# A change to a kernel

A Trainium2 kernel in raw Bass. Each change is traced through the code before it is run; then its result is given, and at the end why.

## The inputs

From the reference program:

~~~python
D_MODEL = 2048
BATCH = 1
SEQ = 512
DEPTH = 1
DEC_BATCH = 1
DEC_SEQ = 32
PAST_LEN = 512
CHUNK = 64
RMS_EPS = 1e-6
GDN_HEADS = 8
GDN_HEAD_DIM = 128
GDN_WIDTH = GDN_HEADS * GDN_HEAD_DIM
GDN_CONV = 4
GDN_CONV_DIM = 3 * GDN_WIDTH
DIFF_HEADS = 8
DIFF_HEAD_DIM = 64
DIFF_V_DIM = 2 * DIFF_HEAD_DIM
DIFF_QK_WIDTH = DIFF_HEADS * 2 * DIFF_HEAD_DIM
DIFF_WIDTH = DIFF_HEADS * DIFF_V_DIM
ATTN_BLOCK = 128
MEM_TOKENS = 256
MEM_HEADS = 4
MEM_HEAD_DIM = D_MODEL // MEM_HEADS
PEER_HEADS = 8
PEER_N_KEYS = 128
PEER_EXPERTS = PEER_N_KEYS * PEER_N_KEYS
PEER_TOPK = 16
PEER_QUERY_DIM = 256
PEER_HALF = PEER_QUERY_DIM // 2
PEER_BLOCK = 128
IN_SIZES = (GDN_CONV_DIM, GDN_WIDTH, GDN_HEADS, GDN_HEADS, DIFF_QK_WIDTH, DIFF_QK_WIDTH, DIFF_WIDTH, D_MODEL, D_MODEL)
IN_COLS = sum(IN_SIZES)
kernel_name = 'hybrid_stream_gdn_diffattn_peer_step'
~~~

The reference program's inputs, by name, type and shape:

~~~text
x_prompt: float32 [1, 512, 2048]
x_sample: float32 [1, 32, 2048]
cache_diff_k: float32 [1, 1, 512, 8, 128]
cache_diff_v: float32 [1, 1, 512, 8, 128]
state_gdn: float32 [1, 1, 8, 128, 128]
state_conv: float32 [1, 1, 3, 3072]
cache_mem_k: float32 [1, 1, 256, 4, 512]
cache_mem_v: float32 [1, 1, 256, 4, 512]
mem_prompt: float32 [1, 256, 2048]
norm_mix_g: float32 [1, 2048]
w_in: float32 [1, 2048, 11280]
gdn_conv_w: float32 [1, 4, 3072]
gdn_a_log: float32 [1, 8]
gdn_dt_bias: float32 [1, 8]
gdn_norm_g: float32 [1, 128]
diff_lambda_q1: float32 [1, 64]
diff_lambda_k1: float32 [1, 64]
diff_lambda_q2: float32 [1, 64]
diff_lambda_k2: float32 [1, 64]
diff_subln_g: float32 [1, 128]
w_branch_a: float32 [1, 1024, 2048]
w_branch_b: float32 [1, 1024, 2048]
w_out: float32 [1, 2048, 2048]
norm_cross_g: float32 [1, 2048]
norm_mem_g: float32 [1, 2048]
w_mq: float32 [1, 2048, 2048]
w_mk: float32 [1, 2048, 2048]
w_mv: float32 [1, 2048, 2048]
w_mo: float32 [1, 2048, 2048]
norm_ffn_g: float32 [1, 2048]
peer_w_q: float32 [1, 2048, 2048]
peer_sub_keys: float32 [1, 8, 2, 128, 128]
peer_u: float32 [1, 16384, 2048]
peer_v: float32 [1, 16384, 2048]
final_norm_g: float32 [2048]
~~~

## The kernel

This version passes the check below. Parts that the changes do not touch are left out, as marked.

~~~python
from contextlib import ExitStack
import numpy as np
import concourse.bass as bass
from concourse import mybir
F32 = mybir.dt.float32
F32R = mybir.dt.float32r
U32 = mybir.dt.uint32
ACT = mybir.ActivationFunctionType
ALU = mybir.AluOpType
AX = mybir.AxisListType
P = 128
D = 2048
KD = D // P
NP_, NS = 512, 32
NT = NP_ + NS
HN = NT // 2
MEM = 256
# ... lines 18 to 23 stand in the diff
MH, MD = 4, 512
EPS = 1e-6
NKEY = 128
TOPK = 16
QT = 5
R = 4
# ... lines 30 to 40 left out
N_FILL, F_GATE = T_MERGE - T_FILL, 24
F_TILE, F_HALF, F_SLOTS = 2 * KD, KD, 2
GDN_FILL = {"c_qb": 8, "c_kv": 16, "d_gu": 4, "d_a": 26, "d_r": (8, 7, 7, 7, 7), "a_x": 4, "d_rr": 9,
            "a_vn": 5, "a_o": 4}
ATT_FILL = {"vt": 6, "a": (10, 9, 11, 13, 13), "aT": (2, 2, 2, 5, 2), "obs": 5}
GDN_UNITS, ATT_UNITS = 128, 80
assert sum(GDN_FILL[k] for k in ("c_qb", "c_kv", "d_gu", "d_a", "d_rr", "a_vn", "a_o")) \
    + sum(GDN_FILL["d_r"]) + 5 * GDN_FILL["a_x"] == GDN_UNITS
assert ATT_FILL["vt"] + sum(ATT_FILL["a"]) + sum(ATT_FILL["aT"]) + ATT_FILL["obs"] == ATT_UNITS
assert GDN_UNITS * (NCH + 1) + ATT_UNITS * HEADS == N_FILL * F_TILE
# ... lines 51 to 56 left out
S_MEM, S_MIX, S_OAB = 0, 4, 4 + KD
S_M, S_H, S_OC = S_OAB + KD, S_OAB + 2 * KD, S_OAB + 3 * KD
S_BEFORE = S_OAB + 4 * KD
E_ROWS, E_V, E_END = 32, 16 + 128, 16 + 128 + 128
N_BLOCKS = NKEY // 8
ROW_B, ROW_C = 16, 24
# ... lines 63 to 69 stand in the diff
N_CONST = _n
SMALL = {}
_n = 0
for _name, _w in [("g_mix", KD), ("g_cross", KD), ("g_mem", KD), ("g_ffn", KD), ("g_final", KD),
                  ("g_gdn", 1), ("g_diff", 1), ("dt_bias", 1), ("a_log", 1), ("lambdas", 4 * 64),
                  ("conv_w", 3 * HEADS * 4), ("conv_state", 3 * HEADS * 3)]:
    SMALL[_name] = (_n, _w)
    _n += _w
N_SMALL = _n
def program(nc, t):
    with ExitStack() as ctx:
        def sem(name):
            return ctx.enter_context(nc.semaphore(name))
# ... lines 83 to 87 left out
        arena = ctx.enter_context(nc.sbuf_tensor("arena", [P, BIG + OAB_N], F32))
        TMP_N = 7744
        tmp = ctx.enter_context(nc.sbuf_tensor("tmp", [P, TMP_N], F32))
# ... lines 91 to 93 left out
        psum = ctx.enter_context(nc.psum_tensor("psum", [P, 8, 512], F32))
        def view(buf, start, *shape):
            n = int(np.prod(shape))
            v = buf[:, start:start + n]
            if len(shape) == 2:
                v = v.rearrange("p (a b) -> p a b", a=shape[0])
            if len(shape) == 3:
                v = v.rearrange("p (a b c) -> p a b c", a=shape[0], b=shape[1])
            return v, start + n
        def cst(name, rows=P):
            o, w = CONST[name]
            return const[0:rows, o:o + w]
        def sml(name):
# ... lines 107 to 113 stand in the diff
        X, _ = view(arena, 0, KD, NT)
        M, _ = view(arena, KD * NT, KD, NT)
        OA, _ = view(arena, BIG, HEADS, NPAD)
        OB, _ = view(arena, BIG + HEADS * NPAD, HEADS, NT)
        OC, _ = view(arena, KD * NT, KD, NT)
# ... lines 119 to 121 left out
        stage = [view(tmp, KD * MEM + 1024 * b, 2, 512)[0] for b in range(2)]
        wba, e = view(tmp, KD * MEM + 2048, KD, 64)
        assert e <= TMP_N - 2 * HN
# ... lines 125 to 137 left out
        root, _ = view(tmp, TMP_N - 2 * HN, 2, HN)
# ... lines 139 to 143 left out
        def norm_squares(act, src, dst):
            for c in range(4):
                nc.scalar.activation(dst[:, 4 * c:4 * c + 4, :], src[:, 4 * c:4 * c + 4, :],
                                     ACT.Square).then_inc(sq_ready, 1)
        def norm_root(act, name):
            act.wait_ge(ss_ready, SUMS[name])
            halves = norm_halves(name)
            nc.scalar.activation(root[:, 0:len(halves), 0:halves[0][1]],
                                 psum[:, 4:4 + len(halves), 0:halves[0][1]],
                                 ACT.Sqrt, bias=eps, scale=1.0 / D).then_inc(root_ready, 1)
# ... lines 154 to 181 left out
        def tile_root(act, name):
            act.wait_ge(ss_ready, SUMS[name])
            nc.scalar.activation(root, psum[:, 4:6, 0:HN], ACT.Sqrt, bias=eps, scale=1.0 / D).then_inc(root_ready, 1)
# ... lines 185 to 212 left out
        xp, e = view(tmp, 0, 3, 3 + NP_ + 3 + NS)
        yc, e = view(tmp, e, 3, NP_ + 3 + NS)
        cq, e = view(tmp, e, 2, NT)
        sqk, e = view(tmp, e, 2, NT)
        rqk = yc
        v_new, e = view(tmp, e, 1, NT)
        v_new = v_new[:, 0, :]
        AT_BG = 12 * HEADS * CH + CH + 16
        assert e <= AT_BG
        BG = tmp[0:64, AT_BG:AT_BG + NPAD]
        conv_out, e = view(tmp, AT_BG + NPAD, HEADS, 18)
        bgt = tmp[0:64, e:e + NPAD]
        assert e + NPAD <= TMP_N
        raw_ready, conv_done, qk_sq, qk_ss = sem("raw_ready"), sem("conv_done"), sem("qk_sq"), sem("qk_ss")
# ... lines 227 to 229 left out
        flat_H = H[:, :, :].rearrange("p a b -> p (a b)")
        chunk = [view(flat_H, 3 * HEADS * CH * b, 3 * HEADS, CH)[0] for b in range(2)]
        Sp, e = view(flat_H, 2 * 3 * HEADS * CH, HEADS, DH)
        AT_FILL_HI = 4 * NP_ + 3 * NT + NP_
        assert e <= AT_FILL_HI and AT_FILL_HI + 2 * D <= KD * NT
# ... lines 235 to 267 stand in the diff
        early, e = view(flat_H, e, 3, NT)
        assert e <= AT_FILL_HI
        late, e = view(flat_H, AT_FILL_HI, 3, NT)
        ndist_s, e = view(flat_H, e, 1, NT)
        rows = [early, late]
        vc, e = view(flat_H, e, 4, DH)
        sc, e = view(flat_H, e, 2, NT)
        pr, e = view(flat_H, e, 1, NT)
        assert e <= KD * NT
        vt, e = view(tmp, 0, QT, DH)
        aT, e = view(tmp, e, 4, P)
        ob, e = view(tmp, e, 1, NT)
        osq, e = view(tmp, e, 1, NT)
        ort, e = view(tmp, e, 2, HN)
        st, e = view(tmp, e, 1, 16)
        assert e <= AT_W
# ... lines 284 to 431 left out
        def _(sp):
# ... lines 433 to 500 left out
            for B in range(N_BLOCKS):
                for half in range(2):
                    for p in range(4):
                        m = 4 * B + p
                        side = half if B % 2 == 0 else 1 - half
                        cols = slice(side * D // 2, (side + 1) * D // 2)
# ... lines 507 to 518 left out
        def _(pool):
# ... lines 520 to 543 left out
            nc.gpsimd.memset(Sp, 0.0).then_inc(zeroed, 1)
            pool.dma_start(t["conv_state"], conv_out).then_inc(outs, 16)
            pool.wait_ge(s["d_s"], NCH)
            pool.dma_start(t["state_p"], Sp).then_inc(outs, 16)
            pool.wait_ge(outs, 32)
            pool.dma_start(Sp, t["state_in"]).then_inc(state_in, 16)
            pool.wait_ge(s["d_s"], NCH + 1)
            pool.dma_start(t["state_s"], Sp).then_inc(outs, 16)
            def rows_of(h):
                for j, src in enumerate((t["q_rows"], t["k_rows"], t["v_rows"])):
                    pool.dma_start(rows[h % 2][:, j, :], src[h]).then_inc(head_in[h % 2], 16)
# ... lines 555 to 638 left out
        def _(pe):
# ... lines 640 to 644 left out
            for g in range(4):
# ... lines 646 to 649 left out
                for kq in range(4):
# ... lines 651 to 654 left out
                    for k in range(4):
                        cols = slice(k * 512, (k + 1) * 512)
# ... lines 657 to 666 left out
            for n in range(KD):
# ... lines 668 to 671 left out
                for k in range(KD):
                    cols = slice(k * P, (k + 1) * P)
# ... lines 674 to 686 left out
            def first_tile(i, j):
# ... lines 688 to 690 left out
                for k in range(KD):
                    cols = slice(k * P, (k + 1) * P)
# ... lines 693 to 699 left out
            with pe.Fori(0, HEADS) as i:
# ... lines 701 to 703 left out
                for j in range(2):
                    for b in range(2):
                        mm = nc.tensor.matmul(aux[j][:, b, :], ones, sqk[:, j, b * HN:(b + 1) * HN],
# ... lines 707 to 709 left out
            def fill(u, units):
                for u in range(u, u + units):
# ... lines 712 to 718 left out
                    cols, tok = slice(k * P, (k + 1) * P), slice(b * HN, (b + 1) * HN)
                    w = hi_of(tile)[:, cols], e_lo[tile % R][:, cols]
                    for n, (a, x) in enumerate(((w[0], p_hi), (w[0], p_lo), (w[1], p_hi))):
# ... lines 722 to 725 left out
                return u + 1
            def gdn_block(c, u):
                one = c + 1
                cols = slice(c * CH, (c + 1) * CH)
                Qc, Kc, Vc = (chunk[c % 2][:, j * HEADS:(j + 1) * HEADS, :] for j in range(3))
# ... lines 731 to 805 stand in the diff
            for c in range(NCH + 1):
                u = gdn_block(c, u)
            pe.wait_ge(s["d_o"], NCH + 1)
            for h in range(HEADS):
                qh, kh, vh = (rows[h % 2][:, j, :] for j in range(3))
                pe.wait_ge(head_in[h % 2], 48 * (h // 2 + 1))
                for b in range(4):
                    nc.tensor.transpose(psum[:, 6, b * P:(b + 1) * P], vh[:, b * P:(b + 1) * P], ident)
                nc.tensor.transpose(psum[0:NS, 7, 0:P], vh[:, NP_:NT], ident).then_inc(at["pvt"], 1)
                u = fill(u, ATT_FILL["vt"])
                for q in range(QT):
# ... lines 817 to 823 left out
                    for m in range(2):
                        r = slice(64 * m, 64 * m + 64)
# ... lines 826 to 903 left out
            def memory_scores(h):
# ... lines 905 to 913 left out
                if h:
                    pe.wait_ge(ca["T"], 2 * h)
# ... lines 916 to 920 left out
            for h in range(MH):
# ... lines 922 to 935 left out
                pe.wait_ge(ca["T"], h * 2 + 2)
# ... lines 937 to 975 left out
            def row_tile(n, r, reg=None, per=0, rows=0):
                pe.wait_ge(w_split, upto(W_BEFORE + n + 1, reg, per))
                pe.wait_ge(hid_free, upto(r + 1, reg, rows))
# ... lines 979 to 983 left out
            def scores(j, reg):
# ... lines 985 to 987 left out
                for q in range(QT):
                    rows = P if q < 4 else NS
# ... lines 990 to 1033 left out
            def pair_tiles(m0, begins, ends, seg, reg=None):
                for p in range(4):
# ... lines 1036 to 1040 left out
                    for d in range(8):
                        if first:
                            pe.wait_ge(y_free, upto(8 * seg + d + 1, reg, 16))
                        for r in range(2):
                            cols = slice((r * 8 + d) * P, (r * 8 + d + 1) * P)
# ... lines 1046 to 1074 left out
            nc.tensor.matmul(psum[:, 4, 0:ND], ones, dense_sq, start=True, stop=True).then_inc(ss_ready, 1)
# ... lines 1076 to 1082 left out
        def _(act):
            act.wait_ge(consts_in, 32)
            act.wait_ge(mem_in, 16)
            def round_w(n, reg=None):
# ... lines 1087 to 1094 left out
                nc.scalar.activation(hi_of(n), ring[:, tile % R, :], ACT.Copy).then_inc(w_rounded, 1)
            def round_src(hi, src, n, k):
                nc.scalar.activation(hi[:, k, :], src[:, k, 0:NT], ACT.Copy).then_inc(src_rounded, 1)
# ... lines 1098 to 1108 left out
            nc.scalar.activation(lamb[:, 2:4], lamb[:, 0:2], ACT.Exp).then_inc(lam_step, 1)
# ... lines 1110 to 1136 left out
            nc.scalar.activation(halves(bgw[32:40, :]), ba[32:40], ACT.Relu, bias=dt).then_inc(ba_free, 1)
# ... lines 1138 to 1141 left out
            nc.scalar.activation(bgt[32:40, 0:NT], bgt[32:40, 0:NT], ACT.Ln, bias=1.0).then_inc(ba_parts, 1)
            state = sml("conv_state").rearrange("p (c n) -> p c n", n=3)
            act.wait_ge(zeroed, 1)
            def first_rows(i, last):
                for j in range(3):
# ... lines 1147 to 1157 left out
                    if j < 2:
# ... lines 1159 to 1163 left out
                        nc.scalar.activation(sqk[:, j, :], cq[:, j, :], ACT.Square).then_inc(qk_sq, 1)
# ... lines 1165 to 1169 left out
                for j in range(2):
                    sq = nc.scalar.activation(halves(rqk[:, j, 0:NT]), aux[j], ACT.Sqrt, bias=eps)
# ... lines 1172 to 1179 left out
            def serve(u, units):
                for half in range(u // F_HALF, (u + units) // F_HALF):
                    n, b, slot = half // 2, half % 2, half % F_SLOTS
                    cols = slice(b * HN, (b + 1) * HN)
                    if n < F_GATE:
                        dst = t[("q_rows", "k_rows", "v_rows")[n % 3]][n // 3][:, cols]
                    else:
                        dst = t["gate_in"][(n - F_GATE) // KD, (n - F_GATE) % KD][:, cols]
# ... lines 1188 to 1190 left out
                    nc.scalar.activation(fst[:, slot, :], psum[:, b, 0:HN], ACT.Copy,
                                         scale=0.125 if n < F_GATE and n % 3 == 0 else 1.0).then_inc(fill_free, 1)
                    act.wait_ge(fill_free, half + 1)
                    act.dma_start(dst, fst[:, slot, :]).then_inc(fill_out[slot], 16)
                    if b == 1 and n != F_GDN - 1:
                        round_w(T_FILL + n + 2)
                return u + units
            def gdn_block(c, dyn, u):
# ... lines 1199 to 1229 stand in the diff
            u = 0
            for c in range(NCH + 1):
                u = gdn_block(c, slice(c * CH, (c + 1) * CH), u)
            act.wait_ge(s["d_o"], NCH + 1)
            act.wait_ge(outs, 48)
            round_w(T_FILL + F_GDN + 1)
            for h in range(HEADS):
                act.wait_ge(at["pvt"], h + 1)
                nc.scalar.activation(vt[:, 0:4, :], psum[:, 6, :].rearrange("p (b n) -> p b n", b=4), ACT.Copy)
                nc.scalar.activation(vt[0:NS, 4, :], psum[0:NS, 7, 0:P], ACT.Copy).then_inc(at["vt"], 1)
                u = serve(u, ATT_FILL["vt"])
                for q in range(QT):
                    w = P * (q + 1) if q < 4 else NT
                    rows_q = P if q < 4 else NS
                    for m in range(2):
                        act.wait_ge(at["m"], h * 10 + (2 * q + m + 1))
                        nc.scalar.activation(sc[0:rows_q, m, 0:w], sc[0:rows_q, m, 0:w], ACT.Exp,
                                             bias=mx[0:rows_q, m:m + 1], accum_out=zz[0:rows_q, m:m + 1])\
# ... lines 1248 to 1250 left out
                    if q < 4:
                        nc.scalar.activation(aT[:, 0:q + 1, :],
                                             psum[:, 6, 0:w].rearrange("p (b n) -> p b n", n=P),
                                             ACT.Copy).then_inc(at["aT"], 1)
                    else:
                        nc.scalar.activation(aT[0:NS, 1, 0:NS], psum[0:NS, 6, P:P + NS], ACT.Copy)
                        nc.scalar.activation(aT[:, 0, :], psum[:, 6, 0:P], ACT.Copy).then_inc(at["aT"], 1)
                    u = serve(u, ATT_FILL["aT"][q])
                    if q == 3:
                        act.wait_ge(at["o"], h * 5 + 4)
                        act.wait_ge(at["done"], h)
                        nc.scalar.activation(ob[:, 0:NP_], psum[:, 7, :], ACT.Copy).then_inc(at["obs"], 1)
# ... lines 1263 to 1267 left out
                nc.scalar.activation(osq[:, NP_:NT], ob[:, NP_:NT], ACT.Square).then_inc(at["obs"], 1)
                u = serve(u, ATT_FILL["obs"])
                act.wait_ge(at["oss"], h + 1)
                nc.scalar.activation(ort, aux[0], ACT.Sqrt, bias=eps, scale=1.0 / DH).then_inc(at["rt"], 1)
            def round_e(n, reg=None, per=0):
# ... lines 1273 to 1280 left out
                nc.scalar.activation(hi_slot(n, reg), e_raw[n % R], ACT.Copy).then_inc(w_rounded, 1)
# ... lines 1282 to 1319 left out
            for h in range(MH):
                act.wait_ge(ca["pT"], h * 2 + 1)
                nc.scalar.activation(pmT, psum[:, 0:2, :], ACT.Copy).then_inc(ca["T"], 1)
                act.wait_ge(ca["pT"], h * 2 + 2)
                nc.scalar.activation(pmTs, psum[:, 6, 0:2 * NS].rearrange("p (b n) -> p b n", b=2),
                                     ACT.Copy).then_inc(ca["T"], 1)
# ... lines 1326 to 1351 left out
            def query_out(n, j, reg=None):
                act.wait_ge(e_end, upto(n + 1, reg, 4))
                nc.scalar.activation(halves(qps[:, j, :]), psum[:, 0:2, 0:HN], ACT.Copy).then_inc(q_free, 1)
                act.drain().then_inc(pk["qs"], 1)
            def row_out(n, r, reg=None, per=0, rows=0):
                act.wait_ge(e_end, upto(n + 1, reg, per))
                if reg is not None or r >= 2:
                    act.wait_ge(hid_out[r % 2], upto(16 * (r // 2), reg, 8 * rows))
# ... lines 1360 to 1376 left out
            for r in range(ROW_B, ROW_C):
                row_out(r + 16, r)
                round_e(r + 18)
                if r == ROW_C - 5:
                    act.wait_ge(pk["top"], 1)
                    nc.scalar.activation(best, best, ACT.Exp).then_inc(pk["gexp"], 1)
# ... lines 1383 to 1388 left out
            def gate_out(step):
# ... lines 1390 to 1394 left out
                nc.scalar.activation(dst, psum[:, 4 + step % 4, :].rearrange("p (n a) -> p n a", n=4),
                                     ACT.Copy).then_inc(pk["gfree"], 1)
                if k == 7:
                    act.drain().then_inc(pk["gev"], 1)
            def round_c(k):
# ... lines 1400 to 1402 left out
                nc.scalar.activation(c_hi[k % 2], hidv[k % 2], ACT.Copy).then_inc(c_rounded, 1)
# ... lines 1404 to 1414 left out
            def dense_square(n):
# ... lines 1416 to 1418 left out
                nc.scalar.activation(dense_rows[n % 3], Y[:, last_order(n), 0:ND], ACT.Square).then_inc(sq_tile, 1)
# ... lines 1420 to 1445 left out
        def _(dve):
# ... lines 1447 to 1453 left out
            nc.vector.tensor_reduce(lamb[:, 0:2], lm2, AX.X,
                                    ALU.add).then_inc(lam_step, 1)
# ... lines 1456 to 1468 left out
            def split_mem(c):
                dve.wait_ge(src_rounded, S_MEM + c + 1)
                nc.vector.tensor_tensor(hm_lo[:, 4 * c:4 * c + 4, :], memT[:, 4 * c:4 * c + 4, :],
                                        as_f32(hm_hi[:, 4 * c:4 * c + 4, :]), ALU.subtract).then_inc(src_split, 1)
# ... lines 1473 to 1512 left out
            def first_rows(i, last):
                at_w = T_GDN + (4 * i if last else 0)
                reg = None if last else i
                for j in range(3):
# ... lines 1517 to 1520 left out
                    for tap in range(1, 4):
                        dve.drain()
                        nc.vector.scalar_tensor_tensor(
                            out=yc[:, j, :], in0=xp[:, j, tap:tap + n],
                            scalar=cw[:, bass.ds(i * 12 + (4 * j + tap), 1)], in1=yc[:, j, :],
                            op0=ALU.mult, op1=ALU.add)
# ... lines 1527 to 1534 left out
                for j in range(2):
                    nc.vector.scalar_tensor_tensor(out=cq[:, j, :], in0=cq[:, j, :],
                                                   scalar=DH ** -0.5 if j == 0 else 1.0,
                                                   in1=rqk[:, j, 0:NT], op0=ALU.mult, op1=ALU.mult)
                dve.drain().then_inc(qk_done, 1)
                split_w(at_w + 5, reg)
# ... lines 1541 to 1605 stand in the diff
                if c == NCH:
# ... lines 1607 to 1613 stand in the diff
                dve.drain()
                nc.vector.tensor_tensor(oS, oS, rto, ALU.mult)
                dve.drain()
                nc.vector.scalar_tensor_tensor(out=OA[:, :, dyn], in0=oS, scalar=sml("g_gdn"), in1=OA[:, :, dyn],
                                               op0=ALU.mult, op1=ALU.mult)
                dve.drain().then_inc(s["d_o"], 1)
            dve.wait_ge(zeroed, 3)
            for c in range(NCH + 1):
                gdn_block(c, slice(c * CH, (c + 1) * CH))
            dve.wait_ge(at["dist_in"], 16)
            slopes = cst("slopes")
# ... lines 1625 to 1635 left out
            def attention_head(h):
                slope = slopes[:, h:h + 1]
                for q in range(QT):
                    w = P * (q + 1) if q < 4 else NT
                    rows = P if q < 4 else NS
# ... lines 1641 to 1664 left out
                    nc.vector.scalar_tensor_tensor(out=pr[0:rows, 0:w], in0=sc[0:rows, 1, 0:w],
                                                   scalar=rz[0:rows, 1:2], in1=sc[0:rows, 0, 0:w],
                                                   op0=ALU.mult, op1=ALU.add).then_inc(at["a"], 1)
# ... lines 1668 to 1694 left out
            def residual(d, first):
                dst = X[:, d, :].rearrange("p (h n) -> p h n", n=HN)
                dve.wait_ge(tile_done, done(first + d))
                nc.vector.tensor_tensor(dst, dst, acc[d % 2], ALU.add).then_inc(acc_free, 1)
# ... lines 1699 to 1759 left out
            def split_h(c):
                dve.wait_ge(src_rounded, S_BEFORE + c + 1)
                dve.wait_ge(pk["hTp"], c + 1)
                nc.vector.tensor_tensor(h_lo[:, 4 * c:4 * c + 4, :], H[:, 4 * c:4 * c + 4, :],
                                        as_f32(h_hi[:, 4 * c:4 * c + 4, :]), ALU.subtract).then_inc(src_split, 1)
# ... lines 1765 to 1786 left out
            def top_keys(i, step):
                half = step % 2
                bank = 4 + 2 * half
# ... lines 1790 to 1855 left out
            with dve.Fori(0, HEADS - 1) as i:
                cols = bass.ds(i * TOPK, TOPK)
# ... lines 1858 to 1867 left out
            cols = slice((HEADS - 1) * TOPK, HEADS * TOPK)
# ... lines 1869 to 1938 left out
            def tail_add(k):
                dve.wait_ge(v_picked[k % 4], 16 * (k // 4 + 1))
                if k == 0:
                    add = nc.vector.tensor_scalar(ytok, pick_v[0], coef_t[:, 0:1], None, ALU.mult)
                else:
                    add = nc.vector.scalar_tensor_tensor(out=ytok, in0=pick_v[k % 4], scalar=coef_t[:, k:k + 1],
                                                         in1=ytok, op0=ALU.mult, op1=ALU.add)
                dve.drain().then_inc(tail_sum, 1)
            def sums(seg):
                for d in range(8):
                    dst = Y[:, 8 * (seg % 2) + d, 0:ND]
                    dve.wait_ge(y_full, 8 * seg + d + 1)
                    nc.vector.tensor_tensor(dst, dst, psum[:, d, 0:ND], ALU.add).then_inc(y_free, 1)
# ... lines 1952 to 1995 left out
            for n, cols in enumerate((slice(0, ND), slice(ND, NT))):
                dve.wait_ge(root_ready, 5 + n)
                nc.vector.reciprocal(flat_root[:, cols], flat_root[:, cols])
# ... lines 1999 to 2006 left out
INPUTS = [("consts", (P, N_CONST)), ("small", (P, N_SMALL)), ("xT", (P, KD, NT)), ("memT", (P, KD, MEM)),
          ("w_ba", (P, KD, 64)), ("weights", (N_WEIGHTS, P, D)), ("uT", (NKEY, P, D)), ("u", (NKEY * P, D)),
          ("v", (NKEY, P, D)),
          ("sub_keys", (P, 2 * HEADS, NKEY)), ("state_in", (P, HEADS, DH)), ("ndist", (P, 4, NP_)),
          ("ndist_s", (NS, NT)), ("cache_k", (HEADS, P, NP_)), ("cache_v", (HEADS, P, 4, DH)),
          ("cmem_k", (KD, P, MEM)), ("cmem_v", (P, 2, D))]
OUTPUTS = [("y", (P, KD, NT)), ("k_rows", (HEADS, P, NT)), ("v_rows", (HEADS, P, NT)),
           ("mem_k", (KD, P, MEM)), ("mem_v", (P, 2, D)), ("state_p", (P, HEADS, DH)),
           ("state_s", (P, HEADS, DH)), ("conv_state", (P, HEADS, 18))]
def constants():
    c = np.zeros((P, N_CONST), np.float32)
    def put(name, a):
        o, w = CONST[name]
        a = np.asarray(a, np.float32)
        c[:a.shape[0], o:o + w] = a
# ... lines 2022 to 2033 stand in the diff
    q, k = np.arange(NP_)[:, None], np.arange(NP_)[None, :]
    dist = np.where(k // CH <= q // CH, -np.abs(q - k), -1e30).astype(np.float32)
    qs, ks = NP_ + np.arange(NS)[:, None], np.arange(NT)[None, :]
    dist_s = np.where(ks // CH <= qs // CH, -np.abs(qs - ks), -1e30).astype(np.float32)
    return c, np.ascontiguousarray(dist.reshape(4, P, NP_).transpose(1, 0, 2)), dist_s
# ... lines 2039 to 2041 left out
def chunked(w):
    return w.T.reshape(w.shape[1] // P, P, w.shape[0]).transpose(1, 0, 2)
def lay_out(i):
    w_in = i["w_in"][0]
    edges = np.cumsum([0, 3072, 1024, 8, 8, 1024, 1024, 1024, D, D])
# ... lines 2047 to 2049 left out
    stream = np.empty((N_WEIGHTS, P, D), np.float32)
# ... lines 2051 to 2055 left out
    for j, w in enumerate((dq_t, dk_t, dv_t)):
# ... lines 2057 to 2067 left out
    def put(name, v, rows=slice(0, P)):
        o, w = SMALL[name]
        small[rows, o:o + w] = v
# ... lines 2071 to 2124 left out
~~~

## The check

Each version is built for the chip and then run in the instruction-level simulator with its race detector on. The run must end, and the outputs must be finite and agree with the reference within bounds. A version can fail by a data race, a semaphore race, a deadlock, NaN or inf, wrong values, a read of memory that it has not written, or a refusal by the build. The simulator fills memory that was never written with NaN and refuses most reads of bytes that still belong to an earlier tile.

## Change 1, to the kernel above

~~~diff
--- before.py
+++ after.py
@@ -18,6 +18,8 @@
 HEADS = 8
 DH = 128
 CH = 64
+HP = HEADS // 2
+HALF = (slice(0, CH), slice(CH, 2 * CH))
 NCH = NP_ // CH
 NPAD = NP_ + CH
 LEVELS = 6
@@ -63,7 +65,7 @@
 ROW_D = ROW_C + 4 * NGT
 CONST = {}
 _n = 0
-for _name, _w in [("ident", P), ("ones", P), ("upper", CH), ("ge", CH), ("strict", CH), ("nstrict", CH),
+for _name, _w in [("ident", P), ("ones", P), ("upper", CH), ("eye", CH), ("strict", CH), ("nstrict", CH),
                   ("levels", LEVELS * CH), ("iota", P), ("eps", 2), ("slopes", HEADS)]:
     CONST[_name] = (_n, _w)
     _n += _w
@@ -107,7 +109,7 @@
             o, w = SMALL[name]
             return small[:, o:o + w]
         ident, ones, iota = cst("ident"), cst("ones"), cst("iota")
-        levels = cst("levels", CH).rearrange("p (l c) -> p l c", l=LEVELS)
+        levels = cst("levels").rearrange("p (l c) -> p l c", l=LEVELS)
         eps = cst("eps")[:, 0:1]
         acc = [psum[:, 2 * b:2 * b + 2, 0:HN] for b in range(2)]
         aux = [psum[:, 4 + 2 * b:6 + 2 * b, 0:HN] for b in range(2)]
@@ -235,33 +237,42 @@
         fst, e = view(tmp, TMP_N - 2 * HN, F_SLOTS, HN)
         assert e <= TMP_N
         e = BIG + HEADS * NPAD
-        Kt, e = view(arena, e, HEADS, DH)
-        Vt, e = view(arena, e, HEADS, DH)
-        VN, e = view(arena, e, HEADS, DH)
-        kd, e = view(arena, e, HEADS, DH)
+        Kt, e = view(arena, e, HP, DH)
+        Vt, e = view(arena, e, HP, DH)
+        VN, e = view(arena, e, HP, DH)
+        kd, e = view(arena, e, HP, DH)
         assert e <= BIG + OAB_N
         e = 0
         blk = {}
-        for name in ("gU", "Dd", "ET", "ES", "EG", "A", "Bl", "kg", "qd", "QKT", "R"):
+        for name in ("gU", "Dd", "ET", "ES", "A", "Bl", "QKT", "R", "T", "XS"):
+            blk[name], e = view(tmp, e, HP, CH)
+        for name in ("EG", "kg", "qd", "sqo", "oS", "rto"):
             blk[name], e = view(tmp, e, HEADS, CH)
-        Tt, e = view(tmp, e, HEADS, CH)
-        bg, e = tmp[0:64, e:e + CH], e + CH
-        gcol, e = tmp[0:64, e:e + 8], e + 8
-        ek, e = tmp[0:64, e:e + 8], e + 8
+        assert e <= AT_BG - CH - 2 * HP
+        e = AT_BG - CH - 2 * HP
+        bg, e = tmp[:, e:e + CH], e + CH
+        gcol, e = tmp[:, e:e + HP], e + HP
+        ek, e = tmp[:, e:e + HP], e + HP
         assert e <= AT_BG, e
-        gU, Dd, ET, ES, EG, A, Bl, kg, qd, QKT, Rt = (blk[n] for n in (
-            "gU", "Dd", "ET", "ES", "EG", "A", "Bl", "kg", "qd", "QKT", "R"))
-        XS, oS, sqo, rto = ES, ET, gU, Dd
+        gU, Dd, ET, ES, A, Bl, QKT, Rt, Tt, XS, EG, kg, qd, sqo, oS, rto = (blk[n] for n in (
+            "gU", "Dd", "ET", "ES", "A", "Bl", "QKT", "R", "T", "XS", "EG", "kg", "qd", "sqo", "oS", "rto"))
         names = ("p_bg d_gu p_kt p_vt a_kvt p_kk p_g d_dd a_exp d_a p_x a_x p_rt d_r p_ks d_rr "
                  "p_vn a_vn p_o p_s d_s a_o p_oss a_rto d_o").split()
         s = {n: sem("gdn_" + n) for n in names}
         state_in, qkv_out, chunk_in = sem("state_in"), sem("qkv_out"), [sem("chunk_in0"), sem("chunk_in1")]
         ROWS_OUT = 16 * 3
         bX, bG, bK, bQ = (psum[:, i, :] for i in range(2, 6))
-        def hc(ap, w=CH):
-            return ap.rearrange("p (h c) -> p h c", c=w)
-        def bW(rows):
-            return psum[0:rows, 6:8, :].rearrange("p b (h c) -> p (b h) c", c=DH)
+        def hc(ap):
+            return ap.rearrange("p (h c) -> p h c", c=CH)
+        def bW(n):
+            return psum[:, 6 + n, :].rearrange("p (h c) -> p h c", c=DH)
+        def left(bank):
+            return hc(bank[:, 0:HP * CH])
+        def right(bank):
+            return hc(bank[:, HP * CH:2 * HP * CH])
+        both = psum[:, 3:5, 0:HP * CH]
+        def by_half(ap):
+            return ap.rearrange("p (s h) c -> p s (h c)", s=2)
         e = 0
         ndist, e = view(flat_H, e, 4, NP_)
         kc, e = view(flat_H, e, 1, NP_)
@@ -731,75 +742,101 @@
                 u = fill(u, GDN_FILL["c_qb"])
                 if c == 0:
                     pe.wait_ge(ba_done, 1)
-                nc.tensor.transpose(bX[0:64, 0:64], BG[:, cols], ident[0:64, 0:64]).then_inc(s["p_bg"], 1)
+                for i, on in enumerate(HALF):
+                    mm = nc.tensor.matmul(bX[on, 0:CH], BG[:, cols], ident[0:CH, i * HP:i * HP + CH],
+                                          start=True, stop=True)
+                mm.then_inc(s["p_bg"], 1)
                 u = fill(u, GDN_FILL["c_kv"])
                 wait_first(chunk_in[c % 2], 16 * (c // 2 + 1))
                 if c:
                     pe.wait_ge(s["d_s"], c)
-                for h in range(HEADS):
-                    mm = nc.tensor.transpose(bW(CH)[:, h, :], Kc[:, h, :], ident)
+                for p in range(HP):
+                    for i, on in enumerate(HALF):
+                        mm = nc.tensor.matmul(bW(0)[on, p, :], Kc[:, i * HP + p, :], ident, start=True, stop=True)
                 mm.then_inc(s["p_kt"], 1)
-                for h in range(HEADS):
-                    nc.tensor.matmul(hc(bK)[0:CH, h, :], Kc[:, h, :], Kc[:, h, :], start=True, stop=True)
-                    mm = nc.tensor.matmul(hc(bQ)[0:CH, h, :], Kc[:, h, :], Qc[:, h, :], start=True, stop=True)
+                if c:
+                    pe.wait_ge(s["a_rto"], c)
+                for p in range(HP):
+                    for i, on in enumerate(HALF):
+                        k = Kc[:, i * HP + p, :]
+                        nc.tensor.matmul(left(bQ)[on, p, :], k, k, start=True, stop=True)
+                    for i, on in enumerate(HALF):
+                        mm = nc.tensor.matmul(right(bQ)[on, p, :], Kc[:, i * HP + p, :], Qc[:, i * HP + p, :],
+                                              start=True, stop=True)
                 mm.then_inc(s["p_kk"], 1)
-                pe.wait_ge(s["a_kvt"], c * 2 + 1)
-                for h in range(HEADS):
-                    mm = nc.tensor.transpose(bW(CH)[:, h, :], Vc[:, h, :], ident)
+                for p in range(HP):
+                    for i, on in enumerate(HALF):
+                        mm = nc.tensor.matmul(bW(1)[on, p, :], Vc[:, i * HP + p, :], ident, start=True, stop=True)
                 mm.then_inc(s["p_vt"], 1)
                 u = fill(u, GDN_FILL["d_gu"])
                 wait_first(s["d_gu"], one)
-                nc.tensor.matmul(bX[0:CH, 64:72], cst("upper", CH), bg[:, 32:40], start=True, stop=True)
-                nc.tensor.matmul(bG, ones[0:CH, :], gU[0:CH, :, :], start=True, stop=True)\
-                    .then_inc(s["p_g"], 1)
+                for on in HALF:
+                    nc.tensor.matmul(bX[on, CH:CH + HP], cst("upper")[on], bg[on, 32:32 + HP], start=True, stop=True)
+                for on in HALF:
+                    nc.tensor.matmul(right(bX)[on], ones[on, 0:CH], gU[on], start=True, stop=True)
+                for i, on in enumerate(HALF):
+                    for to in HALF:
+                        mm = nc.tensor.matmul(both[to, i, :], ones[on, 0:CH], gU[on], start=True, stop=True)
+                mm.then_inc(s["p_g"], 1)
                 u = fill(u, GDN_FILL["d_a"])
                 wait_first(s["d_a"], one)
-                for h in range(HEADS):
-                    mm = nc.tensor.matmul(hc(bX)[0:CH, h, :], Bl[0:CH, h, :], ident[0:CH, 0:CH],
-                                          start=True, stop=True)
+                for p in range(HP):
+                    for on in HALF:
+                        mm = nc.tensor.matmul(left(bX)[on, p, :], Bl[on, p, :], cst("eye")[on], start=True, stop=True)
                 mm.then_inc(s["p_x"], 1)
                 for lv in range(1, LEVELS):
                     u = fill(u, GDN_FILL["d_r"][lv - 1])
                     wait_first(s["d_r"], c * LEVELS + lv)
-                    for h in range(HEADS):
-                        mm = nc.tensor.matmul(hc(bX)[0:CH, h, :], Bl[0:CH, h, :], Rt[0:CH, h, :],
-                                              start=True, stop=True)
+                    for p in range(HP):
+                        for on in HALF:
+                            mm = nc.tensor.matmul(left(bX)[on, p, :], Bl[on, p, :], Rt[on, p, :],
+                                                  start=True, stop=True)
                     mm.then_inc(s["p_x"], 1)
                     u = fill(u, GDN_FILL["a_x"])
                     wait_first(s["a_x"], c * (LEVELS - 1) + lv)
-                    for h in range(HEADS):
-                        nc.tensor.matmul(hc(bG)[0:CH, h, :], Tt[0:CH, h, :], XS[0:CH, h, :],
-                                         start=True, stop=True)
-                    for h in range(HEADS):
-                        mm = nc.tensor.matmul(hc(bK)[0:CH, h, :], XS[0:CH, h, :], Tt[0:CH, h, :],
-                                              start=True, stop=True)
+                    for p in range(HP):
+                        for on in HALF:
+                            nc.tensor.matmul(left(bG)[on, p, :], Tt[on, p, :], XS[on, p, :], start=True, stop=True)
+                    for p in range(HP):
+                        for on in HALF:
+                            mm = nc.tensor.matmul(left(bK)[on, p, :], XS[on, p, :], Tt[on, p, :],
+                                                  start=True, stop=True)
                     mm.then_inc(s["p_rt"], 1)
                 pe.wait_ge(s["a_kvt"], c * 2 + 2)
                 if c == NCH:
                     pe.wait_ge(state_in, 16)
-                for h in range(HEADS):
-                    mm = nc.tensor.matmul(bW(CH)[:, h, :], kg[:, h, :], Sp[:, h, :], start=True, stop=True)
+                for p in range(HP):
+                    for i, on in enumerate(HALF):
+                        mm = nc.tensor.matmul(bW(0)[on, p, :], kg[:, i * HP + p, :], Sp[:, i * HP + p, :],
+                                              start=True, stop=True)
                 mm.then_inc(s["p_ks"], 1)
                 u = fill(u, GDN_FILL["d_rr"])
                 wait_first(s["d_rr"], one)
-                for h in range(HEADS):
-                    mm = nc.tensor.matmul(bW(CH)[:, h, :], Rt[0:CH, h, :], Vt[0:CH, h, :],
-                                          start=True, stop=True)
+                for p in range(HP):
+                    for on in HALF:
+                        mm = nc.tensor.matmul(bW(1)[on, p, :], Rt[on, p, :], Vt[on, p, :], start=True, stop=True)
                 mm.then_inc(s["p_vn"], 1)
                 u = fill(u, GDN_FILL["a_vn"])
                 wait_first(s["a_vn"], one)
-                for h in range(HEADS):
-                    nc.tensor.matmul(hc(bQ)[:, h, :], Sp[:, h, :], qd[:, h, :], start=True, stop=False)
-                    mm = nc.tensor.matmul(hc(bQ)[:, h, :], VN[0:CH, h, :], QKT[0:CH, h, :],
-                                          start=False, stop=True)
+                for p in range(HP):
+                    out = slice(p * CH, (p + 1) * CH)
+                    for i in range(2):
+                        for to in HALF:
+                            nc.tensor.matmul(both[to, i, out], Sp[:, i * HP + p, to], qd[:, i * HP + p, :],
+                                             start=True, stop=False)
+                    for i, on in enumerate(HALF):
+                        for to in HALF:
+                            mm = nc.tensor.matmul(both[to, i, out], VN[on, p, to], QKT[on, p, :],
+                                                  start=False, stop=True)
                 mm.then_inc(s["p_o"], 1)
-                for h in range(HEADS):
-                    mm = nc.tensor.matmul(bW(P)[:, h, :], kd[0:CH, h, :], VN[0:CH, h, :],
-                                          start=True, stop=True)
+                for p in range(HP):
+                    for i, on in enumerate(HALF):
+                        for to in HALF:
+                            mm = nc.tensor.matmul(bW(i)[to, p, :], kd[on, p, to], VN[on, p, :], start=True, stop=True)
                 mm.then_inc(s["p_s"], 1)
                 u = fill(u, GDN_FILL["a_o"])
                 pe.wait_ge(s["a_o"], one)
-                nc.tensor.matmul(bG, ones, sqo, start=True, stop=True).then_inc(s["p_oss"], 1)
+                nc.tensor.matmul(bQ, ones, sqo, start=True, stop=True).then_inc(s["p_oss"], 1)
                 return u
             pe.wait_ge(acc_free, freed(T_FILL + 1))
             u = 0
@@ -1199,31 +1236,31 @@
                 one = c + 1
                 u = serve(u, GDN_FILL["c_qb"] + GDN_FILL["c_kv"])
                 act.wait_ge(s["p_kt"], one)
-                nc.scalar.activation(Kt[0:CH], bW(CH), ACT.Copy).then_inc(s["a_kvt"], 1)
+                nc.scalar.activation(Kt, bW(0), ACT.Copy).then_inc(s["a_kvt"], 1)
                 act.wait_ge(s["p_vt"], one)
-                nc.scalar.activation(Vt[0:CH], bW(CH), ACT.Copy).then_inc(s["a_kvt"], 1)
+                nc.scalar.activation(Vt, bW(1), ACT.Copy).then_inc(s["a_kvt"], 1)
                 u = serve(u, GDN_FILL["d_gu"])
                 act.wait_ge(s["d_dd"], one)
-                nc.scalar.activation(ET[0:CH], ET[0:CH], ACT.Exp)
-                nc.scalar.activation(ES[0:CH], ES[0:CH], ACT.Exp)
-                nc.scalar.activation(ek.unsqueeze(2), Dd[0:CH, :, CH - 1:CH], ACT.Exp)
-                nc.scalar.activation(EG, hc(bG), ACT.Exp).then_inc(s["a_exp"], 1)
+                nc.scalar.activation(ET, ET, ACT.Exp)
+                nc.scalar.activation(ES, ES, ACT.Exp)
+                nc.scalar.activation(ek.unsqueeze(2), Dd[:, :, CH - 1:CH], ACT.Exp)
+                nc.scalar.activation(by_half(EG), both, ACT.Exp).then_inc(s["a_exp"], 1)
                 u = serve(u, GDN_FILL["d_a"])
                 for lv in range(1, LEVELS):
                     u = serve(u, GDN_FILL["d_r"][lv - 1])
                     act.wait_ge(s["p_x"], c * LEVELS + (lv + 1))
-                    nc.scalar.activation(XS[0:CH], hc(bX)[0:CH], ACT.Copy).then_inc(s["a_x"], 1)
+                    nc.scalar.activation(XS, left(bX), ACT.Copy).then_inc(s["a_x"], 1)
                     u = serve(u, GDN_FILL["a_x"])
                 u = serve(u, GDN_FILL["d_rr"])
                 act.wait_ge(s["p_vn"], one)
-                nc.scalar.activation(VN[0:CH], bW(CH), ACT.Copy).then_inc(s["a_vn"], 1)
+                nc.scalar.activation(VN, bW(1), ACT.Copy).then_inc(s["a_vn"], 1)
                 u = serve(u, GDN_FILL["a_vn"])
                 act.wait_ge(s["p_o"], one)
-                nc.scalar.activation(sqo, hc(bQ), ACT.Square).then_inc(s["a_o"], 1)
-                nc.scalar.activation(oS, hc(bQ), ACT.Copy)
+                nc.scalar.activation(by_half(sqo), both, ACT.Square).then_inc(s["a_o"], 1)
+                nc.scalar.activation(by_half(oS), both, ACT.Copy)
                 u = serve(u, GDN_FILL["a_o"])
                 act.wait_ge(s["p_oss"], one)
-                nc.scalar.activation(rto, hc(bG), ACT.Sqrt, bias=eps, scale=1.0 / DH).then_inc(s["a_rto"], 1)
+                nc.scalar.activation(rto, hc(bQ), ACT.Sqrt, bias=eps, scale=1.0 / DH).then_inc(s["a_rto"], 1)
                 return u
             act.wait_ge(ba_done, 1)
             act.wait_ge(qk_done, HEADS)
@@ -1541,65 +1578,64 @@
             with dve.Fori(0, HEADS - 1) as i:
                 first_rows(i, False)
             first_rows(HEADS - 1, True)
-            beta3 = bg[:, 0:HEADS].unsqueeze(2)
+            beta3 = bg[:, 0:HP].unsqueeze(2)
             def over_heads(mask):
-                return mask.unsqueeze(1).to_broadcast([CH, HEADS, CH])
+                return mask.unsqueeze(1).to_broadcast([P, HP, CH])
             def gdn_block(c, dyn):
                 one = c + 1
                 Qc, Kc = chunk[c % 2][:, 0:HEADS, :], chunk[c % 2][:, HEADS:2 * HEADS, :]
                 dve.wait_ge(s["p_bg"], one)
-                nc.vector.tensor_copy(bg, bX[0:CH, 0:CH])
-                dve.drain()
-                nc.vector.tensor_tensor(gU[0:CH], bg[:, 32:40].unsqueeze(2).to_broadcast([CH, HEADS, CH]),
-                                        over_heads(cst("upper", CH)), ALU.mult).then_inc(s["d_gu"], 1)
+                nc.vector.tensor_copy(bg, bX[:, 0:CH])
+                dve.drain()
+                nc.vector.tensor_tensor(gU, bg[:, 32:32 + HP].unsqueeze(2).to_broadcast([P, HP, CH]),
+                                        over_heads(cst("upper")), ALU.mult).then_inc(s["d_gu"], 1)
                 if c:
                     split_w(T_FILL + 4 * c + 1)
                 dve.wait_ge(s["p_g"], one)
-                nc.vector.tensor_copy(gcol, bX[0:CH, 64:72])
-                dve.drain()
-                nc.vector.tensor_tensor(Dd[0:CH], hc(bG)[0:CH],
-                                        gcol.unsqueeze(2).to_broadcast([CH, HEADS, CH]), ALU.subtract)
-                dve.drain()
-                nc.vector.tensor_tensor(ET[0:CH], Dd[0:CH], over_heads(cst("ge", CH)), ALU.mult)
-                nc.vector.tensor_tensor(ES[0:CH], Dd[0:CH], over_heads(cst("nstrict", CH)), ALU.mult)
+                nc.vector.tensor_copy(gcol, bX[:, CH:CH + HP])
+                dve.drain()
+                nc.vector.tensor_tensor(Dd, right(bX), gcol.unsqueeze(2).to_broadcast([P, HP, CH]), ALU.subtract)
+                dve.drain()
+                nc.vector.tensor_tensor(ET, Dd, over_heads(cst("upper")), ALU.mult)
+                nc.vector.tensor_tensor(ES, Dd, over_heads(cst("nstrict")), ALU.mult)
                 dve.drain().then_inc(s["d_dd"], 1)
                 dve.wait_ge(s["a_exp"], one)
                 dve.wait_ge(s["p_kk"], one)
-                nc.vector.tensor_tensor(ES[0:CH], ES[0:CH], over_heads(cst("strict", CH)), ALU.mult)
-                nc.vector.tensor_tensor(ET[0:CH], ET[0:CH], over_heads(cst("ge", CH)), ALU.mult)
-                dve.drain()
-                nc.vector.tensor_tensor(A[0:CH], hc(bK)[0:CH], ES[0:CH], ALU.mult)
-                dve.drain()
-                nc.vector.tensor_tensor(A[0:CH], A[0:CH], beta3.to_broadcast([CH, HEADS, CH]), ALU.mult)
-                dve.drain()
-                nc.vector.tensor_tensor(Bl[0:CH], A[0:CH], over_heads(levels[:, 0, :]), ALU.mult)\
+                nc.vector.tensor_tensor(ES, ES, over_heads(cst("strict")), ALU.mult)
+                nc.vector.tensor_tensor(ET, ET, over_heads(cst("upper")), ALU.mult)
+                dve.drain()
+                nc.vector.tensor_tensor(A, left(bQ), ES, ALU.mult)
+                dve.drain()
+                nc.vector.tensor_tensor(A, A, beta3.to_broadcast([P, HP, CH]), ALU.mult)
+                dve.drain()
+                nc.vector.tensor_tensor(Bl, A, over_heads(levels[:, 0, :]), ALU.mult)\
                     .then_inc(s["d_a"], 1)
-                nc.vector.tensor_tensor(QKT[0:CH], hc(bQ)[0:CH], ET[0:CH], ALU.mult)
+                nc.vector.tensor_tensor(QKT, right(bQ), ET, ALU.mult)
                 dve.wait_ge(s["a_kvt"], c * 2 + 2)
-                nc.vector.tensor_tensor(kd[0:CH], Kt[0:CH], ek.unsqueeze(2).to_broadcast([CH, HEADS, DH]), ALU.mult)
+                nc.vector.tensor_tensor(kd, Kt, ek.unsqueeze(2).to_broadcast([P, HP, DH]), ALU.mult)
                 nc.vector.tensor_tensor(kg, Kc, EG, ALU.mult)
                 nc.vector.tensor_tensor(qd, Qc, EG, ALU.mult)
-                idh = over_heads(ident[0:CH, 0:CH])
+                idh = over_heads(cst("eye"))
                 dve.wait_ge(s["p_x"], c * LEVELS + 1)
-                nc.vector.tensor_tensor(Rt[0:CH], idh, hc(bX)[0:CH], ALU.subtract)
-                nc.vector.tensor_tensor(Tt[0:CH], idh, Bl[0:CH], ALU.subtract)
-                dve.drain()
-                nc.vector.tensor_tensor(Bl[0:CH], A[0:CH], over_heads(levels[:, 1, :]), ALU.mult)\
+                nc.vector.tensor_tensor(Rt, idh, left(bX), ALU.subtract)
+                nc.vector.tensor_tensor(Tt, idh, Bl, ALU.subtract)
+                dve.drain()
+                nc.vector.tensor_tensor(Bl, A, over_heads(levels[:, 1, :]), ALU.mult)\
                     .then_inc(s["d_r"], 1)
                 split_w(T_FILL + 4 * c + 2)
                 for lv in range(1, LEVELS):
                     dve.wait_ge(s["p_rt"], c * (LEVELS - 1) + lv)
-                    nc.vector.tensor_tensor(Rt[0:CH], Rt[0:CH], hc(bG)[0:CH], ALU.subtract)
-                    nc.vector.tensor_tensor(Tt[0:CH], Tt[0:CH], hc(bK)[0:CH], ALU.subtract)
+                    nc.vector.tensor_tensor(Rt, Rt, left(bG), ALU.subtract)
+                    nc.vector.tensor_tensor(Tt, Tt, left(bK), ALU.subtract)
                     if lv + 1 < LEVELS:
-                        nc.vector.tensor_tensor(Bl[0:CH], A[0:CH], over_heads(levels[:, lv + 1, :]), ALU.mult)
+                        nc.vector.tensor_tensor(Bl, A, over_heads(levels[:, lv + 1, :]), ALU.mult)
                     dve.drain().then_inc(s["d_r"], 1)
                     if lv == 2:
                         split_w(T_FILL + 4 * c + 3)
                 dve.wait_ge(s["p_ks"], one)
-                nc.vector.tensor_tensor(Vt[0:CH], Vt[0:CH], bW(CH), ALU.subtract)
-                dve.drain()
-                nc.vector.tensor_tensor(Vt[0:CH], Vt[0:CH], beta3.to_broadcast([CH, HEADS, DH]), ALU.mult)\
+                nc.vector.tensor_tensor(Vt, Vt, bW(0), ALU.subtract)
+                dve.drain()
+                nc.vector.tensor_tensor(Vt, Vt, beta3.to_broadcast([P, HP, DH]), ALU.mult)\
                     .then_inc(s["d_rr"], 1)
                 split_w(T_FILL + 4 * c + 4)
                 dve.wait_ge(s["p_s"], one)
@@ -1607,7 +1643,7 @@
                     dve.wait_ge(state_in, 16)
                 nc.vector.tensor_tensor(Sp, Sp, EG[:, :, CH - 1:CH].to_broadcast([P, HEADS, DH]), ALU.mult)
                 dve.drain()
-                nc.vector.tensor_tensor(Sp, Sp, bW(P), ALU.add)
+                nc.vector.tensor_tensor(Sp, Sp, psum[:, 6:8, :].rearrange("p s (h c) -> p (s h) c", c=DH), ALU.add)
                 dve.drain().then_inc(s["d_s"], 1)
                 dve.wait_ge(s["a_rto"], one)
                 nc.vector.reciprocal(rto, rto)
@@ -2022,12 +2058,12 @@
     i, j = np.arange(CH)[:, None], np.arange(CH)[None, :]
     put("ident", np.eye(P))
     put("ones", np.ones((P, P)))
-    put("upper", i <= j)
-    put("ge", i <= j)
-    put("strict", i > j)
-    put("nstrict", -1.0 * (i > j))
-    put("levels", np.concatenate([(i // (2 << l) == j // (2 << l)) & (i // (1 << l) % 2 == 1)
-                                  & (j // (1 << l) % 2 == 0) for l in range(LEVELS)], 1))
+    put("upper", np.tile(i <= j, (2, 1)))
+    put("eye", np.tile(i == j, (2, 1)))
+    put("strict", np.tile(i > j, (2, 1)))
+    put("nstrict", np.tile(-1.0 * (i > j), (2, 1)))
+    put("levels", np.tile(np.concatenate([(i // (2 << l) == j // (2 << l)) & (i // (1 << l) % 2 == 1)
+                                          & (j // (1 << l) % 2 == 0) for l in range(LEVELS)], 1), (2, 1)))
     put("iota", np.tile(np.arange(P), (P, 1)))
     put("eps", np.full((P, 2), EPS))
     put("slopes", np.tile(2.0 ** (-8.0 * (np.arange(HEADS) + 1) / HEADS), (P, 1)))
~~~

### Trace

1. The hunks in order.
 - Names: `HP = 4`, `HALF` = partitions 0:64 and 64:128.
 - Constants: "ge" becomes "eye" at equal width; `levels` takes 128 rows.
 - Buffers: Kt, Vt, VN, kd have HP heads over 128 partitions. Ten tmp blocks are HP wide, six are HEADS wide. XS, oS, sqo, rto lose their aliases. `bW(n)` is bank 6+n, `left`/`right` are the column halves of a bank, and `both` is banks 3 and 4, columns 0:256.
 - PE block: every matmul is split by head half. A wait on `a_rto` is added and the wait on `a_kvt` c*2+1 goes. K·K and K·Q move to bQ, the output to `both`, and the sum of squares to bQ.
 - ACT and DVE blocks: full-partition accesses to the new views.
 - `constants()`: the masks are tiled twice.

2. Space. Ten blocks of 4*64 = 256 words give 2560, and six of 512 give 3072, for 5632 in all. `AT_BG` = 6144+64+16 = 6224, and the limit is 6224-64-8 = 6152. Then bg ends at 6216, gcol at 6220, ek at 6224. Both asserts hold. The arena views are halved.

3. Do the new positions hit first-phase buffers? xp is 0:1650, yc ends at 3291, cq at 4379, sqk at 5467, v_new at 6011. Before the PE wait on `chunk_in`, DVE writes only bg at 6152 and gU at 0:256. bg overlaps none of these, and gU lies in xp, within the columns of the earlier gU, though it now also covers partitions 64:128. xp's printed reader is DVE itself in `first_rows`. Dd and everything after it follow `p_g`, hence `chunk_in`. The DMA that fills the chunks is among left-out lines, so its own waits are not checked.

4. `p_bg`: `matmul(bX[on, 0:CH], BG[:, cols], ident[0:CH, i*HP:i*HP+CH])`. Out[t, j] = BG[i*4+j, t]. For i=1, identity columns 64:68 have no one in rows 0:64 and give zero. bg[:,0:4] is then beta of heads 4i+j, and bg[:,32:36] comes from BG rows 32+4i+j. Could a NaN row of BG now spread through 0*NaN? The earlier version read the same 64 rows as the input of a transpose and copied the whole result. The writers of BG rows 8:32 and 40:64 are left out, so this is a small open risk.

5. `p_kt`, c=0: lhsT `Kc[:, i*4+p, :]` is [128,64] and the identity is [128,128], so the output is [64,128] at bank 6, partitions `on`. Bank 7 receives V the same way. Is the removed `a_kvt` wait needed? ACT reads bank 6 while PE writes bank 7, which are different banks. Bank 6 is next written by `p_ks`, after `a_kvt` c*2+2. For c≥1, `pe.wait_ge(s["d_s"], c)` covers DVE's last read of banks 6 and 7. The question closes.

6. bQ. `p_kk` writes left = KK and right = KQ, all with K=128. The reads are A from left(bQ) and QKT from right(bQ), both after the `p_kk` wait. The next writer is `p_oss`, long after `d_rr`, which DVE increments after QKT and several drains. ACT then reads bQ for rto, and block c+1 overwrites it after `pe.wait_ge(s["a_rto"], c)`. Middle trip c=4: ACT has made 4 increments by the end of block 3. Could this wait deadlock? ACT needs only `p_oss` 4, which PE issued at the end of block 3, and ACT does that before serving the fills of block 4. At c=8 the value is 8 and nine are made in total. No cycle.

7. `both`. `p_g` writes bank 3+i from row half `on` to both output halves. The previous contents were read by ACT's Square and by the oS Copy, and the Copy has no increment. The rto activation follows the Copy on ACT, a strict FIFO by the Trainium skill's TensorE page, and its `a_rto` is waited for before `p_g`. ACT reads `both` into EG and increments `a_exp`. DVE waits on that before `d_a`, and PE waits on `d_a` and later `a_x` before `left(bG)` and `left(bK)`. The last DVE read of these, at lv=5, precedes `d_r` after a drain and then `d_rr`, for which PE waits before `p_o`. Ordered.

8. Row tiles. The PSUM page of the Trainium skill warns that different row tiles writing one bank × quadrant collide.
 - `p_g`: bX[on] comes from rows `on`; `both[to, i]` comes only from rows of half i. One row tile per bank and quadrant.
 - `p_x`, `p_rt`, `p_vn`: rows `on` to partitions `on`.
 - `p_s`: `bW(i)[to]` from rows of half i only.
 - `p_o`: bank i gets a K=128 matmul, then rows of half i. No two 64-row tiles share a bank. The page's measured case is two row tiles of one tiling mode, and it does not say what a K=128 write followed by a K=64 write does. Both are in PE program order, and the TensorE page says matmuls start and complete in that order.
 - Across phases, bank 3's high half gets row half 0 in `p_g` and row half 1 in `p_rt`, with `d_a` and `a_x` between them.

9. Accumulation bits in `p_o`. For each p, the four starts hit (bank 3, low), (bank 3, high), (bank 4, low), (bank 4, high). Each clears only its own bank × quadrants. The four `start=False` matmuls then add to the same columns `out`. The next p starts only after they are issued, and its clear affects bits, not finished data. Sound.

10. `bX`. bg is read from columns 0:64 before `d_gu`. Then columns 64:68 get gcol and 256:512 get the cumulative row. `start=True` in the second write does not erase 64:68, since only bits are cleared. DVE reads both before `d_dd`, and `p_x` writes left(bX) after `d_a`. Bank 2 is then shared in time only by waits: XS is read under `a_x`, Rt under `d_r`.

11. Values. `right(bX)[on]` is the cumulative g of heads 4i+p down each half's 64 rows, and gcol is its column form, so Dd = G_j - G_i per head. ek takes j=63. "upper" and "ge" held the same `i <= j`, so replacing one by the other changes nothing. "eye" tiled gives an identity in each half. `by_half` maps head 4s+h to bank s, columns 64h, which agrees with `p_o` and `p_g`. The Sp add merges banks 6:8 as (s h) with strides 512 = 4*128, head 4i+p. kd[on,p,to] by VN[on,p] gives rows `to` of the state. The output adds Sp[:,head,to] by qd to VN[on,p,to] by QKT[on,p]. All agree.

12. Reuse of SBUF across blocks. oS and rto of block c are read by DVE before `d_o`; ACT rewrites them after `p_o` of c+1, which needs DVE's `d_rr` of c+1. sqo is read by `p_oss`, earlier in PE order than the next `p_o`. XS now has its own space. kg and qd are rewritten after `p_kk` c+1, behind the PE's reads of block c. VN and kd are read by `p_s`, covered by `d_s`. Kt is read by DVE before `d_s`. No gap.

13. Operand legality. DVE operands start at partition 0 throughout, with one PSUM input at most. Matmul operands start at 0 or 64, and each output stays within one bank: `both[to, i, :]` is 256 columns and bQ is 512. A 2-D output with a 3-D gU already stood in the replaced `bG` line; in the new line the counts are equal (256 against 4*64).

14. Weighing. No fault is established. The riskiest new access is PE's overwrite of `both` and bQ in the next block against ACT's uncounted oS Copy of `both` and its rto read of bQ; `pe.wait_ge(s["a_rto"], c)` closes it. Remaining doubt lies in left-out users of `ge`, `hc` or `bW`, in the unused rows of BG, and in the mixed row sizes of `p_o`. The forecast is a pass.

Verdict before the run: it passes the check (chance of passing: 82 in 100).

### Result

The version passed the check.

## Why change 1 passed

A near version failed with a data race:

~~~text
RaceCondition: Single-core race (core 0)
WRITE(tmp) without proper synchronization with prior op READ(tmp) that updates qkv_out to 400, but this WRITE only waited on qkv_out >= 384. The prior op is SDMA packets on SWDGE queue 0 (qPoolDynamic) engines 0,1,2,3,4,5,6,7,8,9,10,11,12,13,14,15 (#44 on engine 0).
Prior Instruction I-1106 :  PL DMACopy wait:S[raw_ready]>=32 out=[dt.float32@qkv_set+1695744:[[576, 128], [1, 544]]] in=[dt.float32@tmp_set+5467:[[7744, 128], [1, 544]]] queue=qPoolDynamic mode=Copy oob_is_err=True cce_op=AluOpType.bypass single_packet=False ant_dge_precooked=False  update:S[qkv_out]+=16
[cut]
~~~

From that version to this one:

~~~diff
--- before.py
+++ after.py
@@ -249,4 +249,6 @@
         for name in ("EG", "kg", "qd", "sqo", "oS", "rto"):
             blk[name], e = view(tmp, e, HEADS, CH)
+        assert e <= AT_BG - CH - 2 * HP
+        e = AT_BG - CH - 2 * HP
         bg, e = tmp[:, e:e + CH], e + CH
         gcol, e = tmp[:, e:e + HP], e + HP
~~~

The place most easily broken is where `bg` lies in `tmp`. In `gdn_block` DVE writes it with `nc.vector.tensor_copy(bg, bX[:, 0:CH])` after waiting there only for `p_bg`, which PE raises before its `chunk_in` wait. Nothing printed there waits for the first phase's output DMAs.

Those DMAs read `v_new`. By the printed views it occupies words 5467 to 6011, and I-1106 reads exactly 544 words from `tmp_set+5467`.

The new blocks end at 10*256 + 6*512 = 5632. Without `e = AT_BG - CH - 2 * HP`, `bg` would be 5632:5696, inside `v_new`. The near version's message agrees: the DMA raises `qkv_out` to 400, while the write had waited only for 384. The writing instruction is cut, but the two versions differ only in where `bg`, `gcol` and `ek` lie, and of these only `bg` is written before `chunk_in` orders anything.

The added line puts `bg` at 6152:6216, above 6011, and the assert keeps the blocks below it. `gcol` and `ek` end at 6224, which is `AT_BG`. Before the change twelve HEADS-wide blocks put `bg` at 6144:6208, so size alone protected it.

The deciding rule comes from the message: a write must be ordered after a pending DMA read of the same bytes. The addresses come from the code.

The trace in hindsight. The forecast was right, by the right cause. Step 3 decided it: it recounted `v_new` to 6011, placed `bg` at 6152 and saw that DVE writes it before `chunk_in` orders anything. Two phrases of step 1 are false against the diff, without weight for the verdict: not every matmul is split by head half, since `nc.tensor.matmul(bQ, ones, sqo, start=True, stop=True)` is one whole matmul, and K·Q did not move to bQ but was there before and now takes its right half.

Step 14 ranked `both` and bQ as riskiest, though the near run broke at `bg`. Step 3's chunk waits and step 4's BG rows rested on left-out lines; the simulator's pass settles both for the check, as it does the mixed row sizes of step 8. Step 8 used the measured bank × quadrant case, while the vendor guide quoted on the PSUM page speaks of the whole bank for row tiles. `p_x` writes one bank from two row tiles at different quadrants; on a chip that is not run.

To carry over. When a change shrinks the blocks laid out ahead of a buffer in reused scratch memory, recompute that buffer's words and compare them with every earlier-phase buffer a DMA may still be reading, especially for writes made before the phase's first ordering wait.
